# A change to a kernel

A Trainium2 kernel in raw Bass. Each change is traced through the code before it is run; then its result is given, and at the end why.

## The inputs

From the reference program:

~~~python
D_MODEL = 1024
BATCH = 1
SEQ = 256
DEPTH = 2
HEAD_DIM = 64
RMS_EPS = 1e-6
Q_BLOCK = 128
SPARSE_Q_BLOCK = 64
MLA_HEADS = 8
MLA_NOPE = 64
MLA_ROPE = 32
MLA_QK = MLA_NOPE + MLA_ROPE
MLA_V = 64
MLA_Q_RANK = 768
MLA_KV_RANK = 256
ROPE_THETA = 10000.0
MOBA_HEADS = 4
MOBA_BLOCK = 256
MOBA_TOPK = 3
DSA_HEADS = 4
IDX_HEADS = 16
IDX_DIM = 32
DSA_TOPK = 256
D_FF = -(-8 * D_MODEL // (3 * 256)) * 256
IN_WIDTHS = (MLA_Q_RANK, MLA_KV_RANK, MLA_ROPE,
             3 * MOBA_HEADS * HEAD_DIM, 3 * DSA_HEADS * HEAD_DIM,
             IDX_HEADS * IDX_DIM, IDX_DIM, IDX_HEADS, 3 * D_MODEL)
N_IN = sum(IN_WIDTHS)
kernel_name = "hybrid_mla_moba_dsa_gated_block"
_drawn_inputs = setup_inputs
def setup_inputs(seed: int = 0) -> dict:
    key = jax.random.key(seed)
    ks = iter(jax.random.split(key, 32))
    L, D = DEPTH, D_MODEL
    def w(shape, fan_in):
        return jax.random.normal(next(ks), shape, jnp.float32) * fan_in ** -0.5
    def gain(n):
        return 1.0 + 0.02 * jax.random.normal(next(ks), (L, n), jnp.float32)
    return {
        "x": jax.random.normal(next(ks), (BATCH, SEQ, D), jnp.float32),
        "c": jax.random.normal(next(ks), (BATCH, D), jnp.float32),
        "w_ada": w((L, D, 6 * D), D),
        "b_ada": 0.02 * jax.random.normal(next(ks), (L, 6 * D), jnp.float32),
        "norm1": gain(D),
        "w_in": w((L, D, N_IN), D),
        "g_cq": gain(MLA_Q_RANK),
        "w_uq": w((L, MLA_Q_RANK, MLA_HEADS * MLA_QK), MLA_Q_RANK),
        "g_ckv": gain(MLA_KV_RANK),
        "w_ukv": w((L, MLA_KV_RANK, MLA_HEADS * (MLA_NOPE + MLA_V)), MLA_KV_RANK),
        "qn_mla": gain(MLA_QK),
        "kn_mla": gain(MLA_QK),
        "qn_moba": gain(HEAD_DIM),
        "kn_moba": gain(HEAD_DIM),
        "qn_dsa": gain(HEAD_DIM),
        "kn_dsa": gain(HEAD_DIM),
        "w_br_a": w((L, MLA_HEADS * MLA_V, D), MLA_HEADS * MLA_V),
        "w_br_b": w((L, MOBA_HEADS * HEAD_DIM, D), MOBA_HEADS * HEAD_DIM),
        "w_br_c": w((L, DSA_HEADS * HEAD_DIM, D), DSA_HEADS * HEAD_DIM),
        "w_out": w((L, D, D), D),
        "norm2": gain(D),
        "w_gu": w((L, D, 2 * D_FF), D),
        "w_down": w((L, D_FF, D), D_FF),
    }
def setup_inputs(seed=0):
    import zlib
    import numpy as np
    out = dict(_drawn_inputs(seed))
    spreads = {}
    factors = {'g_cq': 8.0,
     'g_ckv': 7.176,
     'qn_mla': 8.0,
     'kn_mla': 8.0,
     'qn_moba': 8.0,
     'kn_moba': 7.447,
     'qn_dsa': 8.0,
     'kn_dsa': 8.0}
    for name, (base, spread) in spreads.items():
        noise = np.random.default_rng([zlib.crc32(name.encode()), seed]).standard_normal(out[name].shape)
        drawn = base * np.exp(spread * noise) if base else spread * noise
        out[name] = __import__('jax').numpy.asarray(drawn.astype(out[name].dtype))
    for name, factor in factors.items():
        out[name] = (out[name] * factor).astype(out[name].dtype)
    return out
~~~

## The kernel

This version passes the check below. Parts that the changes do not touch are left out, as marked.

~~~python
from contextlib import ExitStack
import numpy as np
import concourse.bass as bass
from concourse import mybir
F32 = mybir.dt.float32
F32R = mybir.dt.float32r
ALU = mybir.AluOpType
ACT = mybir.ActivationFunctionType
AX_X = mybir.AxisListType.X
P = 128
D = 1024
T = 256
DEPTH = 2
KT = D // P
TT = T // P
HD = 64
EPS = 1e-6
ROPE_THETA = 10000.0
A_HEADS, A_NOPE, A_ROPE, A_QK, A_V = 8, 64, 32, 96, 64
Q_RANK, KV_RANK = 768, 256
B_HEADS = C_HEADS = 4
IDX_HEADS, IDX_DIM = 16, 32
N_KEEP = min(256, T // 4)
D_FF = -(-8 * D // (3 * 256)) * 256
# ... lines 25 to 31 left out
C_G = C_IW + IDX_HEADS
C_BV = C_B + 2 * B_HEADS * HD
C_CV = C_C + 2 * C_HEADS * HD
RING = 3
SLAB = 2048
PA, PB = 2048, C_G - 2048
CB = PB // 3
FG = D_FF // 256
S_A = 0
S_B = S_A + KT
# ... lines 42 to 46 left out
S_OUT = S_BR + 4
S_FF = S_OUT + 4
S_DOWN0 = S_FF + 4
S_PAIR = S_DOWN0 + 1
NS = S_PAIR + 3 * (FG - 2) + 1
# ... lines 52 to 57 left out
SH1, SC1, G1, SH2, SC2, G2 = (KT * j for j in range(6))
ADA = [(SH1 + c, SC1 + c) for c in range(KT)] + [(G1 + c, G1 + c + 1) for c in range(0, KT, 2)] \
# ... lines 60 to 71 stand in the diff
K_COS = K_ND + P + T
K_SIN = K_COS + TT * A_ROPE
K_FAC = K_SIN + TT * A_ROPE
K_ALL = K_FAC + 2 * TT * 2 * B_HEADS
# ... lines 76 to 82 left out
        at = tok * P
# ... lines 84 to 98 left out
        self.sem, self.per_layer = sem, per_layer
    def at(self, l, n):
        return l * self.per_layer + n
class Chain:
    def __init__(self, eng, event):
        self.eng, self.event, self.n = eng, event, 0
# ... lines 105 to 120 left out
HEADS = [("b", h) for h in range(B_HEADS)] + [("a", h) for h in range(A_HEADS)] + [("c", h) for h in range(C_HEADS)]
NH = len(HEADS)
# ... lines 123 to 128 left out
NORM_BANKS = ((6, 7), (2, 3))
def build(nc, x, c, ada, slabs, vec, gain_rows, const, out):
    with ExitStack() as ctx:
        def sb(name, shape, dt=F32):
            return ctx.enter_context(nc.sbuf_tensor(name, shape, dt))
        def event(name, per_layer):
            return Event(ctx.enter_context(nc.semaphore(name)), per_layer)
        raw = sb("raw", [P, RING, SLAB])
        w_hi = sb("w_hi", [P, RING, SLAB], F32R)
        w_lo = sb("w_lo", [P, RING, SLAB], F32R)
        x_t = sb("x_t", [P, KT, T])
        h_hi = sb("h_hi", [P, KT, T], F32R)
        h_lo = sb("h_lo", [P, KT, T], F32R)
        proj = sb("proj", [P, TT, C_G])
# ... lines 143 to 145 left out
        kz_t = sb("kz_t", [P, 8, T])
        acc = sb("acc", [P, 3072])
        ikz = sb("ikz", [P, 4, T])
        score = sb("score", [P, P + T])
        sel_nd = sb("sel_nd", [P, P + T])
        konst = sb("konst", [P, K_ALL])
        gains = sb("gains", [P, N_GAIN])
        cols = sb("cols", [P, DEPTH, ROWS])
        mod = sb("mod", [P, DEPTH, 48])
        coef = sb("coef", [P, DEPTH, 16])
        cond = sb("cond", [P, D])
        ones = sb("ones", [P, 2])
        rstd = sb("rstd", [P, T])
        small = sb("small", [P, 64])
        eps = small[:, 0:1]
# ... lines 161 to 168 left out
        std_t = small[:, 8:10]
# ... lines 170 to 175 left out
        front_w = front[:, :, :].rearrange("p a b -> p (a b)")
# ... lines 177 to 192 left out
        glu_hi = [yh[:, 512 * i:512 * (i + 1)] for i in range(2)]
# ... lines 194 to 202 stand in the diff
        def gate(g):
            if g < 6:
                at = [C_IQ, 1024, C_C][g // 2]
# ... lines 206 to 216 stand in the diff
        raw_in = [event(f"raw_in{i}", 0) for i in range(RING)]
        gains_in = event("gains_in", 16)
# ... lines 219 to 235 stand in the diff
        pb_done = event("pb_done", 5)
# ... lines 237 to 239 left out
        ik_tp = event("ik_tp", 1)
        iqt_done = event("iqt_done", 2)
        ikz_done = event("ikz_done", 4)
# ... lines 243 to 269 left out
        scored = event("scored", NH)
# ... lines 271 to 276 left out
        pv_done = event("pv_done", NH)
# ... lines 278 to 296 left out
        def _(sp):
            def load(l, s):
                n = l * NS + s
                if n >= RING:
                    sp.wait_ge(lo_ready.sem, n - RING + 1)
                w = slab_words(s)
                sp.dma_start(raw[:, n % RING, 0:w], slabs[l, s, :, 0:w]).then_inc(raw_in[n % RING].sem, 16)
            def load_ada_pro(k):
# ... lines 305 to 311 stand in the diff
            load(0, 1)
            load_ada_pro(2)
            load(0, 2)
# ... lines 315 to 320 stand in the diff
                        if l:
                            sp.wait_ge(mqk_done.sem, mqk_done.at(l - 1, 2))
                        sp.dma_start(gains[:], gain_rows[l].partition_broadcast(P)).then_inc(gains_in.sem, 16)
                    load(l, s)
            for k in range(0, KT, 2):
                sp.wait_ge(x_done.sem, x_done.at(DEPTH - 1, 8 + k + 2))
                sp.dma_start(out[:, k * T:(k + 2) * T], x_t[:, k:k + 2, :].rearrange("p a t -> p (a t)"))\
                    .then_inc(out_stored.sem, 16)
# ... lines 329 to 355 stand in the diff
            def passes(b_out, st_hi, st_lo, mv_hi, mv_lo, start, stop):
                nc.tensor.matmul(b_out, st_hi, mv_hi, start=start, stop=False, skip_group_check=True)
# ... lines 358 to 364 left out
            def channel_slab(slot, tiles, first, final):
# ... lines 366 to 378 stand in the diff
                    last = nc.tensor.transpose(bank[NORM_BANKS[which][1]][:, t * P:(t + 1) * P], rs_rep[:, t, :], ident)
                last.then_inc(rs_tp.sem, 1)
            def gate_slab(l, g, tiles=(0, 1)):
                s = gate_slab_no(g)
                slot = slab(l, s)
# ... lines 384 to 390 left out
            def token_slab(l, s, n_k, k0, width, n_chunk, cw, b0, first, final):
                slot = slab(l, s)
                for t in range(TT):
                    for ch in range(n_chunk):
                        for kk in range(n_k):
# ... lines 396 to 401 left out
                            last = nc.tensor.matmul(o, a_hi, w_lo[:, slot, at:at + cw], start=False,
                                                    stop=(final and kk == n_k - 1))
# ... lines 404 to 414 stand in the diff
                        hh, hl = h_hi[:, k, t * P:(t + 1) * P], h_lo[:, k, t * P:(t + 1) * P]
# ... lines 416 to 422 stand in the diff
                                last.then_inc(pa_done.sem, 1)
                    last.then_inc(slab_used.sem, 1)
                for k in range(KT):
                    slot = slab(l, S_B + k)
                    for t in range(TT):
                        hh, hl = h_hi[:, k, t * P:(t + 1) * P], h_lo[:, k, t * P:(t + 1) * P]
                        for cc in range(3):
                            if k == 0:
                                pe.wait_ge(chunk_out.sem, chunk_out.at(l, 3 * t + cc + 1))
                            wh, wl = w_hi[:, slot, CB * cc:CB * (cc + 1)], w_lo[:, slot, CB * cc:CB * (cc + 1)]
# ... lines 433 to 549 left out
                for hf in range(2):
# ... lines 551 to 560 left out
                    slot = slab(l, s)
                    branch(slot, banks[0], 0, 0, 4).then_inc(slab_used.sem, 1)
                    slot = slab(l, s + 1)
# ... lines 564 to 568 left out
                for o in range(4):
# ... lines 570 to 573 left out
                    slot = slab(l, S_OUT + o)
                    hi, lo = [h_hi[:, 4 * kh + k, :] for k in range(4)], [h_lo[:, 4 * kh + k, :] for k in range(4)]
                    for m in range(4):
                        last = channel_tile(slot, bank[(6, 0)[ch] + m // 2][:, (m % 2) * T:(m % 2 + 1) * T], m * P,
                                            [512 * k for k in range(4)], hi, lo, m % 2 == 0, kh == 0, kh == 1)
                        if m == 3:
                            last.then_inc(slab_used.sem, 1)
                        elif kh and m == 1:
                            last.then_inc(xo_done.sem, 1)
# ... lines 583 to 592 stand in the diff
                    pe.wait_ge(glu_done.sem, glu_done.at(l, i - 1))
                    for kg in range(2):
                        slot = slab(l, gu_slab(i, kg))
                        hi, lo = [h_hi[:, 4 * kg + k, :] for k in range(4)], [h_lo[:, 4 * kg + k, :] for k in range(4)]
                        channel_slab(slot, [(bank[4 + 2 * par + e][:, m * T:(m + 1) * T], 256 * e + m * P,
                                             [512 * k for k in range(4)], hi, lo, m == 0)
                                            for e in range(2) for m in range(2)],
                                     kg == 0, kg == 1).then_inc(slab_used.sem, 1)
                def gate_up_tiles(slot, k, i):
                    for e in range(2):
                        for m in range(2):
                            col = 1024 * (k % 2) + 512 * i + 256 * e + m * P
# ... lines 605 to 608 left out
                def down(i):
                    par = i % 2
                    slot = slab(l, down_slab(i))
# ... lines 612 to 614 left out
                    for m in range(KT):
                        last = channel_tile(slot, bank[m // 2][:, (m % 2) * T:(m % 2 + 1) * T], m * P, [0, D], hi, lo,
                                            m % 2 == 0, i == 0, i == FG - 1)
# ... lines 618 to 625 stand in the diff
                    for k in (2 * q, 2 * q + 1):
                        pe.wait_ge(hlo_done.sem, hlo_done.at(l, KT + k + 1))
                        gate_up_tiles(slot, k, 0)
                        last = gate_up_tiles(slot, k, 1)
                    last.then_inc(slab_used.sem, 1)
                slots = [slab(l, S_FF + 2), slab(l, S_FF + 3)]
                for i in range(2):
                    for k in range(4, KT):
# ... lines 634 to 636 left out
                        if i == 1 and k % 2:
                            last.then_inc(slab_used.sem, 1)
# ... lines 639 to 641 left out
                for i in range(2, FG):
                    gate_up(i)
# ... lines 644 to 659 stand in the diff
            def hi(l, s):
                n, w = l * NS + s, slab_words(s)
                act.wait_ge(raw_in[n % RING].sem, 16 * (n // RING + 1))
                if n >= RING:
# ... lines 664 to 691 stand in the diff
                nc.scalar.activation(gate(g), bank[gate_bank(g)][:, :], ACT.Tanh, scale=0.5).then_inc(gate_out.sem, 1)
            def pass_a_out(l, n):
                if n < 7:
                    act.wait_ge(pa_done.sem, pa_done.at(l, n + 1))
                else:
                    act.wait_ge(slab_used.sem, slab_used.at(l, S_A + KT))
                at = PB + 512 * (n % 4)
                nc.scalar.activation(proj[:, n // 4, at:at + 512], bank[n][:, :], ACT.Copy).then_inc(chunk_out.sem, 1)
            def pass_b_out(l, n):
                if n < 5:
                    act.wait_ge(pb_done.sem, pb_done.at(l, n + 1))
                else:
                    act.wait_ge(slab_used.sem, slab_used.at(l, S_B + KT))
                at = CB * (n % 3)
# ... lines 706 to 722 stand in the diff
                hi(l, S_B + 1)
# ... lines 724 to 729 left out
                for j in range(2):
                    nc.scalar.activation(iq_t[:, 2 * j:2 * j + 2, :].rearrange("p a t -> p (a t)"), bank[6 + j][:, :],
                                         ACT.Copy).then_inc(iqt_done.sem, 1)
# ... lines 733 to 737 left out
                for n in range(6):
# ... lines 739 to 744 stand in the diff
                            act.wait_ge(cq_ss.sem, cq_ss.at(l, t + 1))
# ... lines 746 to 749 left out
                for k in range(KT):
                    nc.scalar.activation(y_hi[:, k, :], bank[k // 2][:, (k % 2) * T:(k % 2 + 1) * T], ACT.Copy,
                                         scale=cols[:, l, R_GQ + k:R_GQ + k + 1]).then_inc(cq_hi.sem, 1)
# ... lines 753 to 759 left out
                for m, n in ((0, Q_RANK), (1, KV_RANK)):
                    nc.scalar.activation(ssc[:, 2 * m:2 * m + 2], ssc[:, 2 * m:2 * m + 2], ACT.Sqrt, bias=eps,
                                         scale=1.0 / n).then_inc(cq_std.sem, 1)
# ... lines 763 to 773 left out
                for t in range(TT):
                    for ch in range(2):
                        at = t * Q_RANK + 384 * ch
                        nc.scalar.activation(q_a[:, at:at + 384], bank[2 * t + ch][:, 0:384], ACT.Copy,
                                             scale=ssc[:, t:t + 1]).then_inc(uq_out.sem, 1)
# ... lines 779 to 822 left out
                def expo(n):
# ... lines 824 to 826 left out
                    for t, (c0, c1) in enumerate(((0, P), (P, P + T))):
                        nc.scalar.activation(p_sb[n % 4][:, c0:c1], p_sb[n % 4][:, c0:c1], ACT.Exp,
                                             bias=negmax[n % 2][:, t:t + 1], scale=slope,
# ... lines 830 to 847 left out
                for hf in range(2):
                    for m in range(2):
                        hi(l, S_BR + 2 + 2 * hf + m)
                    for q in range(2):
                        act.wait_ge(m_done.sem, m_done.at(l, 2 * hf + q + 1))
                        k = 4 * hf + 2 * q
                        nc.scalar.activation(h_hi[:, k:k + 2, :].rearrange("p a t -> p (a t)"),
                                             merged(hf)[:, 512 * q:512 * (q + 1)], ACT.Copy, scale=0.5)\
# ... lines 856 to 866 stand in the diff
                    if i == 0:
                        act.wait_ge(gu_first.sem, gu_first.at(l, 1))
                    else:
                        act.wait_ge(slab_used.sem, slab_used.at(l, (S_FF + 3 if i == 1 else gu_slab(i, 1)) + 1))
                    nc.scalar.activation(silu_g[par], bank[4 + 2 * par][:, :], ACT.Silu).then_inc(silu_done.sem, 1)
                    act.wait_ge(glu_done.sem, glu_done.at(l, i + 1))
                    nc.scalar.activation(glu_hi[par], glu[par], ACT.Copy).then_inc(glu_hi_done.sem, 1)
# ... lines 874 to 886 left out
                hi(l, down_slab(FG - 1))
# ... lines 888 to 899 stand in the diff
                nc.vector.tensor_tensor(w_lo[:, n % RING, 0:w], raw[:, n % RING, 0:w], w_hi[:, n % RING, 0:w],
                                        ALU.subtract).then_inc(lo_ready.sem, 1)
            def ada_sum(place, l, tile):
                for e, col in enumerate(ADA[tile]):
                    w = place[:, D * e:D * (e + 1)]
                    ins = nc.vector.tensor_tensor_reduce(w, w, cond[:], 1.0, cols[:, l, col:col + 1], ALU.mult, ALU.add,
                                                         mod[:, l, col:col + 1])
                ins.then_inc(ada_used.sem, 1)
            state = {"ada": 0}
# ... lines 909 to 916 stand in the diff
                at, row = (SC2, R_N2) if which else (SC1, R_N1)
# ... lines 918 to 920 left out
            def norm_rs(l, which):
# ... lines 922 to 968 stand in the diff
                                          proj[:, t, C_IK:C_IK + IDX_DIM].unsqueeze(1).to_broadcast([P, 4, IDX_DIM]))\
                        .then_inc(ikrep_done.sem, 1)
# ... lines 971 to 982 stand in the diff
                    nc.vector.tensor_copy(ikz[q, r, :], bank[6][q, 0:T]).then_inc(ikz_done.sem, 1)
# ... lines 984 to 989 stand in the diff
                    nc.vector.scalar_tensor_tensor(out=y_lo[:, k, :], in0=bank[k // 2][:, (k % 2) * T:(k % 2 + 1) * T],
# ... lines 991 to 996 stand in the diff
                        .then_inc(pss_done.sem, 1)
                pair_sums(0, ss16)
# ... lines 999 to 1004 stand in the diff
                sin = konst[:, K_SIN:K_SIN + TT * A_ROPE].rearrange("p (t d) -> p t d", t=TT)
# ... lines 1006 to 1011 left out
                link(nc.vector.tensor_tensor(krw[:, :, half:], kr[:, :, 0:half], sin[:, :, half:], ALU.mult))
# ... lines 1013 to 1018 stand in the diff
                    v = proj[:, :, base:base + 512].rearrange("p t (g d) -> p t g d", d=HD)
# ... lines 1020 to 1135 left out
                for n in range(NH + 5):
# ... lines 1137 to 1140 left out
                    if 5 <= n < NH + 4 and n % 2:
                        pair = (n - 5) // 2
                        dve.wait_ge(y_hi_done.sem, y_hi_done.at(l, pair + 1))
                        nc.vector.tensor_tensor(y_lo[:, PAIR_Y[pair], :], bank[2 + pair % 2][:, 0:T],
                                                y_hi[:, PAIR_Y[pair], :], ALU.subtract).then_inc(y_lo_done.sem, 1)
# ... lines 1146 to 1148 left out
                        if step < 16:
                            top_keys(step // 8, 1)
# ... lines 1151 to 1162 stand in the diff
                                                       scalar=1.0, in1=bank[banks[0] + q][:, :], op0=ALU.add,
                                                       op1=ALU.mult).then_inc(m_first.sem, 1)
                    dve.wait_ge(m_first.sem, m_first.at(l, 2 * hf + 2))
                    dve.wait_ge(slab_used.sem, slab_used.at(l, S_BR + 2 * hf + 2))
                    for q in range(2):
# ... lines 1168 to 1176 left out
                        nc.vector.tensor_tensor(m_, m_, dst[2], ALU.add).then_inc(m_done.sem, 1)
                    for q in range(2):
                        k = 4 * hf + 2 * q
                        dve.wait_ge(m_hi.sem, m_hi.at(l, 2 * hf + q + 1))
                        nc.vector.scalar_tensor_tensor(out=h_lo[:, k:k + 2, :].rearrange("p a t -> p (a t)"),
                                                       in0=merged(hf)[:, 512 * q:512 * (q + 1)], scalar=0.5,
                                                       in1=h_hi[:, k:k + 2, :].rearrange("p a t -> p (a t)"),
# ... lines 1184 to 1191 stand in the diff
                    if k == 4:
                        lo(l, S_FF + 1)
                    if k % 4 == 0:
                        dve.wait_ge(xo_done.sem, xo_done.at(l, k // 4 + 1))
                    elif k % 4 == 2:
                        dve.wait_ge(slab_used.sem, slab_used.at(l, S_OUT + 3 + k // 4))
# ... lines 1198 to 1203 left out
                def glu_step(i):
# ... lines 1205 to 1208 left out
                    dve.wait_ge(glu_hi_done.sem, glu_hi_done.at(l, i + 1))
                    nc.vector.tensor_tensor(glu_lo[par], glu[par], glu_hi[par], ALU.subtract)\
# ... lines 1211 to 1217 stand in the diff
                lo(l, S_FF + 3)
# ... lines 1219 to 1232 left out
                    ada_step(i)
# ... lines 1234 to 1242 stand in the diff
                        dve.wait_ge(slab_used.sem, slab_used.at(l, NS))
                    nc.vector.scalar_tensor_tensor(out=x_t[:, k, :], in0=bank[k // 2][:, (k % 2) * T:(k % 2 + 1) * T],
                                                   scalar=mod[:, l, G2 + k:G2 + k + 1], in1=x_t[:, k, :], op0=ALU.mult,
                                                   op1=ALU.add).then_inc(x_done.sem, 1)
# ... lines 1247 to 1284 left out
        for e, col in enumerate(cols):
# ... lines 1286 to 1309 left out
~~~

## The check

Each version is built for the chip and then run in the instruction-level simulator with its race detector on. The run must end, and the outputs must be finite and agree with the reference within bounds. A version can fail by a data race, a semaphore race, a deadlock, NaN or inf, wrong values, a read of memory that it has not written, or a refusal by the build. The simulator fills memory that was never written with NaN and refuses most reads of bytes that still belong to an earlier tile. The race detector takes semaphore waits and drains, with what follows from them, as order. Queue order serves between TensorE's matmuls and transposes, except in the row-tile case below; on another engine it does not order a compute instruction's write after an earlier compute instruction's read, whatever the distance. It also counts as data races, when nothing orders them, two engines on one PSUM bank and 32-partition quadrant, reads included; two matmuls from different row tiles of one tiling mode into one bank and quadrant; and two Pool instructions in which different Q7 cores both read or both write the same 16 partitions, the cores being counted from each operand's start partition. A wait on an engine's compute instruction covers its earlier compute instructions. Most reads of SBUF or PSUM bytes last written under another tensor's name are refused, padding included.

## Change 1, to the kernel above

~~~diff
--- before.py
+++ after.py
@@ -60,12 +60,12 @@
     + [(SH2 + c, SC2 + c) for c in range(KT)] + [(G2 + c, G2 + c + 1) for c in range(0, KT, 2)]
 A_P, A_B, A_W, A_F = 0, 8, 12, 20
 N_ADA = len(ADA)
-ADA_B = [(0, A_B + i) for i in range(4)]
-ADA_W = [(0, A_W + i) for i in range(8)]
-ADA_F = [(0, A_F + i) for i in range(4)] + [(1, A_P + i) for i in range(8)] + [(1, A_W + i) for i in range(8)]
-ADA_B1 = [(1, A_B + i) for i in range(4)]
-ADA_F1 = [(1, A_F + i) for i in range(4)]
-ADA_SEQ = ADA_B + ADA_W + ADA_F + ADA_B1 + ADA_F1
+ADA_SEQ = []
+for _l in range(DEPTH):
+    _tiles = [(_l, A_B + i) for i in range(12)]
+    ADA_SEQ += [(*_tiles[i], i % 3) for i in range(6)] + [(*_tiles[i], i % 2) for i in range(6, 12)]
+    _tiles = [(_l, A_F + i) for i in range(4)] + ([(_l + 1, A_P + i) for i in range(8)] if _l + 1 < DEPTH else [])
+    ADA_SEQ += [(*t, i % 3) for i, t in enumerate(_tiles)]
 K_ID = 0
 K_CM = K_ID + P
 K_ND = K_CM + P + T
@@ -194,9 +194,11 @@
         glu_lo = [yl[:, 512 * i:512 * (i + 1)] for i in range(2)]
         ada_pro = [front_w[:, 2048 * i:2048 * (i + 1)] for i in range(4)] \
             + [acc[:, 0:2048], proj[:, 0, 0:2048], proj[:, 1, 0:2048]]
-        ada_raw = [front_w[:, 2048 * i:2048 * (i + 1)] for i in range(2)]
-        norm_sq = [proj[:, 0, 2048 + T * i:2048 + T * (i + 1)] for i in range(4)]
+        ada_raw = [front_w[:, 2048 * i:2048 * (i + 1)] for i in range(2)] + [acc[:, 0:2048]]
+        norm_sq = [proj[:, i // 2, 2048 + 2 * T * (i % 2):2048 + 2 * T * (i % 2 + 1)] for i in range(4)]
         norm_x = [proj[:, 1, 2048 + T * i:2048 + T * (i + 1)] for i in range(4)]
+        norm_h = [proj[:, 0, 2048 + T * i:2048 + T * (i + 1)] for i in range(4)]
+        ones_row = sel_nd[0:1, T:T + P]
         rs_rep = sel_nd[:, 0:T].rearrange("p (t m) -> p t m", t=TT)
         def merged(hf):
             return proj[:, hf, 0:1024]
@@ -206,11 +208,13 @@
                 return proj[:, g % 2, at:at + 512]
             return own[:, (g - 6) * 512:(g - 5) * 512]
         bank = [ctx.enter_context(nc.psum_tensor(f"bank{i}", [P, 512], F32)) for i in range(8)]
-        x_in = event("x_in", 0)
+        x_in = [event(f"x_in{m}", 0) for m in range(2)]
         konst_in = event("konst_in", 0)
         vec_in = event("vec_in", 0)
         cond_in = event("cond_in", 0)
+        cond_row = event("cond_row", 0)
         cond_ok = event("cond_ok", 0)
+        ident_in = event("ident_in", 0)
         ones_ok = event("ones_ok", 0)
         zeros_ok = event("zeros_ok", 0)
         apro_in = [event(f"apro_in{i}", 0) for i in range(KT)]
@@ -219,17 +223,19 @@
         hi_ready = event("hi_ready", NS)
         lo_ready = event("lo_ready", NS)
         slab_used = event("slab_used", NS)
-        ada_in = [event(f"ada_in{i}", 0) for i in range(2)]
+        ada_in = [event(f"ada_in{i}", 0) for i in range(3)]
         ada_used = event("ada_used", 0)
         coef_done = event("coef_done", 2)
         x_done = event("x_done", 16)
-        sq_done = event("sq_done", 16)
-        ss_done = event("ss_done", 16)
+        sqv_done = event("sqv_done", 0)
+        sq_done = event("sq_done", 8)
+        ss_done = event("ss_done", 2)
         std_done = event("std_done", 2)
         rs_done = event("rs_done", 2)
         rs_tp = event("rs_tp", 2)
         rstd_done = event("rstd_done", 2)
-        hn_done = event("hn_done", 16)
+        xr_done = event("xr_done", 8)
+        hs_done = event("hs_done", 16)
         hhi_done = event("hhi_done", 16)
         hlo_done = event("hlo_done", 16)
         pa_done = event("pa_done", 7)
@@ -305,7 +311,10 @@
                 if k == 7:
                     sp.wait_ge(coef_done.sem, 1)
                 sp.dma_start(ada_pro[k % 7], ada[0, A_P + k]).then_inc(apro_in[k].sem, 16)
-            sp.dma_start(x_t[:, :, :].rearrange("p a t -> p (a t)"), x).then_inc(x_in.sem, 16)
+            sp.dma_start(cond[0:1, :], c.unsqueeze(0)).then_inc(cond_in.sem, 16)
+            for m in range(2):
+                sp.dma_start(x_t[:, 4 * m:4 * m + 4, :].rearrange("p a t -> p (a t)"),
+                             x[:, 4 * T * m:4 * T * (m + 1)]).then_inc(x_in[m].sem, 16)
             load_ada_pro(0)
             load(0, 0)
             load_ada_pro(1)
@@ -315,6 +324,7 @@
             for k in range(3, KT):
                 load_ada_pro(k)
                 load(0, k)
+            sp.dma_start(konst[:, P:], const[:, P:]).then_inc(konst_in.sem, 16)
             for l in range(DEPTH):
                 for s in range(KT if l == 0 else 0, NS):
                     if s == S_B:
@@ -329,27 +339,42 @@
             sp.wait_ge(out_stored.sem, 16 * KT // 2)
         @block.gpsimd
         def _(pool):
+            nc.gpsimd.memset(eps, EPS).then_inc(zeros_ok.sem, 1)
+            nc.gpsimd.memset(ones_row, 1.0).then_inc(ones_ok.sem, 1)
             nc.gpsimd.memset(ones[:], 1.0).then_inc(ones_ok.sem, 1)
-            nc.gpsimd.memset(eps, EPS).then_inc(zeros_ok.sem, 1)
             nc.gpsimd.memset(kz_t[:], 0.0).then_inc(zeros_ok.sem, 1)
             nc.gpsimd.memset(ikz[:], 0.0).then_inc(zeros_ok.sem, 1)
             def load_ada(n):
-                pool.wait_ge(ada_used.sem, KT + n - 1 if n > 1 else KT)
-                l, tile = ADA_SEQ[n]
-                pool.dma_start(ada_raw[n % 2], ada[l, tile]).then_inc(ada_in[n % 2].sem, 16)
+                l, tile, place = ADA_SEQ[n]
+                before = [i for i in range(n) if ADA_SEQ[i][2] == place]
+                pool.wait_ge(ada_used.sem, KT + (before[-1] + 1 if before else 0))
+                pool.dma_start(ada_raw[place], ada[l, tile]).then_inc(ada_in[place].sem, 16)
             n = 0
             for l in range(DEPTH):
-                for _ in range(4):
+                for _ in range(10):
                     load_ada(n)
                     n += 1
-                pool.wait_ge(scored.sem, scored.at(l, NH))
-                for _ in range(len(ADA_W) + len(ADA_F) if l == 0 else len(ADA_F1)):
+                pool.wait_ge(scored.sem, scored.at(l, B_HEADS + A_HEADS))
+                for _ in range(2):
+                    load_ada(n)
+                    n += 1
+                pool.wait_ge(pv_done.sem, pv_done.at(l, NH))
+                for _ in range(12 if l + 1 < DEPTH else 4):
                     load_ada(n)
                     n += 1
         @block.tensor
         def _(pe):
             pe.wait_ge(ones_ok.sem, 1)
-            pe.wait_ge(konst_in.sem, 16)
+            pe.wait_ge(cond_in.sem, 16)
+            for m in range(2):
+                last = nc.tensor.matmul(bank[m][:, :], ones_row, cond[0:1, 512 * m:512 * (m + 1)], start=True, stop=True)
+            last.then_inc(cond_row.sem, 1)
+            def busy(n):
+                for _ in range(n):
+                    nc.tensor.matmul(bank[2][:, 0:T], kz_t[:, 0, 0:P], kz_t[:, 0, :], start=True, stop=True)
+            pe.wait_ge(zeros_ok.sem, 2)
+            busy(5)
+            pe.wait_ge(ones_ok.sem, 2)
             def slab(l, s):
                 pe.wait_ge(lo_ready.sem, lo_ready.at(l, s + 1))
                 return (l * NS + s) % RING
@@ -366,13 +391,20 @@
                 for o, col, offs, act_hi, act_lo, opens in tiles:
                     last = channel_tile(slot, o, col, offs, act_hi, act_lo, opens, first, final)
                 return last
-            def norm_sum(l, which, k):
-                pe.wait_ge(sq_done.sem, sq_done.at(l, 8 * which + k + 1))
+            def norm_sum(l, which, p):
+                if l == 0 and which == 0 and p < 2:
+                    pe.wait_ge(sqv_done.sem, p + 1)
+                else:
+                    pe.wait_ge(sq_done.sem, sq_done.at(l, 4 * which + p - 1))
                 b = bank[NORM_BANKS[which][0]]
-                for t in range(TT):
-                    last = nc.tensor.matmul(b[:, t:t + 1], norm_sq[k % 4][:, t * P:(t + 1) * P], ones[:, 0:1],
-                                            start=(k == 0 and t == 0), stop=(k == KT - 1), skip_group_check=True)
-                last.then_inc(ss_done.sem, 1)
+                for kk in range(2):
+                    for t in range(TT):
+                        at = kk * T + t * P
+                        last = nc.tensor.matmul(b[:, t:t + 1], norm_sq[p][:, at:at + P], ones[:, 0:1],
+                                                start=(p == 0 and kk == 0 and t == 0), stop=(p == 3 and kk == 1),
+                                                skip_group_check=True)
+                if p == 3:
+                    last.then_inc(ss_done.sem, 1)
             def norm_spread(l, which):
                 pe.wait_ge(rs_done.sem, rs_done.at(l, which + 1))
                 for t in range(TT):
@@ -404,11 +436,31 @@
                 last.then_inc(slab_used.sem, 1)
             for l in range(DEPTH):
                 if l == 0:
-                    for k in range(KT):
-                        norm_sum(0, 0, k)
+                    for p in range(4):
+                        norm_sum(0, 0, p)
+                    busy(3)
+                    pe.wait_ge(ident_in.sem, 16)
                 norm_spread(l, 0)
+                if l == 0:
+                    busy(4)
                 pe.wait_ge(rstd_done.sem, rstd_done.at(l, 1))
                 for k in range(KT):
+                    if k == 0:
+                        pe.wait_ge(hi_ready.sem, hi_ready.at(l, S_A + 1))
+                        pe.wait_ge(hhi_done.sem, hhi_done.at(l, 1))
+                        slot = (l * NS + S_A) % RING
+                        tiles = [(bank[4 * t + cc][:, :], slice(t * P, (t + 1) * P), slice(512 * cc, 512 * (cc + 1)))
+                                 for t in range(TT) for cc in range(4)]
+                        for o, at, col in tiles:
+                            nc.tensor.matmul(o, h_hi[:, 0, at], w_hi[:, slot, col], start=True, stop=False)
+                        pe.wait_ge(hlo_done.sem, hlo_done.at(l, 1))
+                        for o, at, col in tiles:
+                            nc.tensor.matmul(o, h_lo[:, 0, at], w_hi[:, slot, col], start=False, stop=False)
+                        slab(l, S_A)
+                        for o, at, col in tiles:
+                            last = nc.tensor.matmul(o, h_hi[:, 0, at], w_lo[:, slot, col], start=False, stop=False)
+                        last.then_inc(slab_used.sem, 1)
+                        continue
                     slot = slab(l, S_A + k)
                     pe.wait_ge(hlo_done.sem, hlo_done.at(l, k + 1))
                     for t in range(TT):
@@ -416,7 +468,7 @@
                         for cc in range(4):
                             wh, wl = w_hi[:, slot, 512 * cc:512 * (cc + 1)], w_lo[:, slot, 512 * cc:512 * (cc + 1)]
                             o = bank[4 * t + cc][:, :]
-                            nc.tensor.matmul(o, hh, wh, start=(k == 0), stop=False)
+                            nc.tensor.matmul(o, hh, wh, start=False, stop=False)
                             nc.tensor.matmul(o, hl, wh, start=False, stop=False)
                             last = nc.tensor.matmul(o, hh, wl, start=False, stop=(k == KT - 1))
                             if k == KT - 1 and 4 * t + cc < 7:
@@ -583,10 +635,9 @@
                         if o == 3 and m in (1, 2):
                             if m == 1:
                                 pe.wait_ge(m_done.sem, m_done.at(l, 4))
-                            norm_sum(l, 1, 2 * m - 2)
-                            norm_sum(l, 1, 2 * m - 1)
-                for k in range(4, KT):
-                    norm_sum(l, 1, k)
+                            norm_sum(l, 1, m - 1)
+                for p in range(2, 4):
+                    norm_sum(l, 1, p)
                 norm_spread(l, 1)
                 def gate_up(i):
                     par = i % 2
@@ -618,8 +669,8 @@
                         if i == FG - 1 and m < KT - 1:
                             if m % 2:
                                 last.then_inc(xd_done.sem, 1)
-                            if l + 1 < DEPTH and m >= 3:
-                                norm_sum(l + 1, 0, m - 3)
+                            if l + 1 < DEPTH and m == 5:
+                                norm_sum(l + 1, 0, 0)
                     last.then_inc(slab_used.sem, 1)
                 for q in range(2):
                     slot = slab(l, S_FF + q)
@@ -644,16 +695,12 @@
                     down(i - 1)
                 down(FG - 1)
                 if l + 1 < DEPTH:
-                    for k in range(4, KT):
-                        norm_sum(l + 1, 0, k)
+                    for p in range(1, 4):
+                        norm_sum(l + 1, 0, p)
         @block.scalar
         def _(act):
             nc.scalar.dma_start(cols[:, :, :].rearrange("p l r -> p (l r)"), vec).then_inc(vec_in.sem, 16)
-            nc.scalar.dma_start(cond[:], c.partition_broadcast(P)).then_inc(cond_in.sem, 16)
-            nc.scalar.dma_start(konst[:], const).then_inc(konst_in.sem, 16)
-            act.wait_ge(cond_in.sem, 16)
-            nc.scalar.activation(cond[:], cond[:], ACT.Silu).then_inc(cond_ok.sem, 1)
-            act.wait_ge(zeros_ok.sem, 3)
+            nc.scalar.dma_start(konst[:, 0:P], const[:, 0:P]).then_inc(ident_in.sem, 16)
             link = Chain(act, act_chain)
             def table(func):
                 link(nc.scalar.activation(small[:, 7:8], eps, func))
@@ -664,28 +711,41 @@
                     act.wait_ge(slab_used.sem, n - RING + 1)
                 nc.scalar.activation(w_hi[:, n % RING, 0:w], raw[:, n % RING, 0:w], ACT.Copy).then_inc(hi_ready.sem, 1)
             def norm_squares(l, which):
-                table(ACT.Sqrt)
+                for p in range(4):
+                    if which:
+                        act.wait_ge(x_done.sem, x_done.at(l, 2 * p + 2))
+                    elif l:
+                        act.wait_ge(x_done.sem, x_done.at(l - 1, 8 + 2 * p + 2))
+                    elif p < 2:
+                        continue
+                    else:
+                        act.wait_ge(x_in[1].sem, 16)
+                    nc.scalar.activation(norm_sq[p], x_t[:, 2 * p:2 * p + 2, :].rearrange("p a t -> p (a t)"),
+                                         ACT.Square).then_inc(sq_done.sem, 1)
+            def norm_std(l, which):
+                act.wait_ge(ss_done.sem, ss_done.at(l, which + 1))
+                nc.scalar.activation(std_t, bank[NORM_BANKS[which][0]][:, 0:TT], ACT.Sqrt, bias=eps, scale=1.0 / D)\
+                    .then_inc(std_done.sem, 1)
+            def norm_scaled(l, which, k):
+                act.wait_ge(xr_done.sem, xr_done.at(l, 4 * which + k // 2 + 1))
+                if k >= 4:
+                    act.wait_ge(hlo_done.sem, hlo_done.at(l, KT * which + k - 3))
+                at = (SH2 if which else SH1) + k
+                nc.scalar.activation(norm_h[k % 4], norm_x[k % 4], ACT.Identity, bias=mod[:, l, at:at + 1],
+                                     scale=coef[:, l, 8 * which + k:8 * which + k + 1]).then_inc(hs_done.sem, 1)
+            def norm_hi(l, which, k):
+                act.wait_ge(hs_done.sem, hs_done.at(l, KT * which + k + 1))
+                nc.scalar.activation(h_hi[:, k, :], norm_h[k % 4], ACT.Copy).then_inc(hhi_done.sem, 1)
+            def norm_tiles(l, which):
+                norm_scaled(l, which, 0)
                 for k in range(KT):
-                    if which:
-                        act.wait_ge(x_done.sem, x_done.at(l, k + 1))
-                    elif l:
-                        act.wait_ge(x_done.sem, x_done.at(l - 1, 8 + k + 1))
-                    elif k == 0:
-                        act.wait_ge(x_in.sem, 16)
-                    if k >= 4:
-                        act.wait_ge(ss_done.sem, ss_done.at(l, 8 * which + k - 3))
-                    nc.scalar.activation(norm_sq[k % 4], x_t[:, k, :], ACT.Square).then_inc(sq_done.sem, 1)
-            def norm_scale(l, which):
-                sums, spread = NORM_BANKS[which]
-                act.wait_ge(ss_done.sem, ss_done.at(l, 8 * which + KT))
-                nc.scalar.activation(std_t, bank[sums][:, 0:TT], ACT.Sqrt, bias=eps, scale=1.0 / D)\
-                    .then_inc(std_done.sem, 1)
-                act.wait_ge(rs_tp.sem, rs_tp.at(l, which + 1))
-                nc.scalar.activation(rstd[:], bank[spread][:, 0:T], ACT.Copy).then_inc(rstd_done.sem, 1)
-            def norm_hi(l, which, k):
-                act.wait_ge(hn_done.sem, hn_done.at(l, KT * which + k + 1))
-                shift = mod[:, l, (SH2 if which else SH1) + k:(SH2 if which else SH1) + k + 1]
-                nc.scalar.activation(h_hi[:, k, :], norm_x[k % 4], ACT.Identity, bias=shift).then_inc(hhi_done.sem, 1)
+                    if k == 0:
+                        norm_hi(l, which, 0)
+                        norm_scaled(l, which, 1)
+                        continue
+                    if k + 1 < KT:
+                        norm_scaled(l, which, k + 1)
+                    norm_hi(l, which, k)
             def gate_act(l, g):
                 s = gate_slab_no(g)
                 act.wait_ge(slab_used.sem, slab_used.at(l, s + 1))
@@ -706,17 +766,25 @@
                 nc.scalar.activation(proj[:, n // 3, at:at + CB], bank[n][:, 0:CB], ACT.Copy).then_inc(chunk_out.sem, 1)
             for l in range(DEPTH):
                 if l == 0:
+                    act.wait_ge(zeros_ok.sem, 1)
+                    table(ACT.Silu)
+                    act.wait_ge(cond_row.sem, 1)
+                    for m in range(2):
+                        nc.scalar.activation(cond[:, 512 * m:512 * (m + 1)], bank[m][:, :], ACT.Silu)\
+                            .then_inc(cond_ok.sem, 1)
+                    table(ACT.Sqrt)
                     norm_squares(0, 0)
+                    norm_std(0, 0)
                     hi(0, S_A)
-                    norm_scale(0, 0)
-                    norm_hi(0, 0, 0)
-                    for k in range(1, KT):
-                        hi(0, S_A + k)
+                    for k in range(KT):
+                        act.wait_ge(coef_done.sem, k + 1)
+                        norm_scaled(0, 0, k)
                         norm_hi(0, 0, k)
+                        if k + 1 < KT:
+                            hi(0, S_A + k + 1)
                 else:
-                    norm_scale(l, 0)
-                    for k in range(KT):
-                        norm_hi(l, 0, k)
+                    norm_std(l, 0)
+                    norm_tiles(l, 0)
                     for k in range(2, KT):
                         hi(l, S_A + k)
                 hi(l, S_B)
@@ -739,6 +807,7 @@
                     pass_b_out(l, n)
                 hi(l, S_UQ)
                 act.wait_ge(chunk_out.sem, chunk_out.at(l, 14))
+                act.wait_ge(ada_used.sem, KT + (24 if l else 0) + 6)
                 for m, (c0, n) in enumerate(((0, Q_RANK), (Q_RANK, KV_RANK))):
                     for t in range(TT):
                         if m:
@@ -856,11 +925,11 @@
                             .then_inc(m_hi.sem, 1)
                 for s in range(S_OUT + 2, S_FF + 2):
                     hi(l, s)
+                table(ACT.Sqrt)
                 norm_squares(l, 1)
+                norm_std(l, 1)
                 hi(l, S_FF + 2)
-                norm_scale(l, 1)
-                for k in range(KT):
-                    norm_hi(l, 1, k)
+                norm_tiles(l, 1)
                 table(ACT.Silu)
                 def silu_glu(i):
                     par = i % 2
@@ -888,12 +957,19 @@
                 if l + 1 < DEPTH:
                     for k in range(2):
                         hi(l + 1, S_A + k)
+                    table(ACT.Sqrt)
                     norm_squares(l + 1, 0)
         @block.vector
         def _(dve):
             link = Chain(dve, dve_chain)
+            for p in range(2):
+                if p == 0:
+                    dve.wait_ge(x_in[0].sem, 16)
+                xs = x_t[:, 2 * p:2 * p + 2, :].rearrange("p a t -> p (a t)")
+                nc.vector.tensor_tensor(norm_sq[p], xs, xs, ALU.mult).then_inc(sqv_done.sem, 1)
+            dve.wait_ge(zeros_ok.sem, 3)
             dve.wait_ge(vec_in.sem, 16)
-            dve.wait_ge(cond_ok.sem, 1)
+            dve.wait_ge(cond_ok.sem, 2)
             def lo(l, s):
                 n, w = l * NS + s, slab_words(s)
                 dve.wait_ge(hi_ready.sem, n + 1)
@@ -909,8 +985,9 @@
             def ada_next(count=1):
                 for _ in range(count):
                     n = state["ada"]
-                    dve.wait_ge(ada_in[n % 2].sem, 16 * (n // 2 + 1))
-                    ada_sum(ada_raw[n % 2], *ADA_SEQ[n])
+                    l, tile, place = ADA_SEQ[n]
+                    dve.wait_ge(ada_in[place].sem, 16 * sum(t[2] == place for t in ADA_SEQ[:n + 1]))
+                    ada_sum(ada_raw[place], l, tile)
                     state["ada"] = n + 1
             def scale_coef(l, which, k0, n):
                 dve.wait_ge(ada_used.sem, KT + state["ada"] if l or which else k0 + 1)
@@ -922,47 +999,52 @@
                 dve.wait_ge(std_done.sem, std_done.at(l, which + 1))
                 link(nc.vector.reciprocal(rs_t, std_t))
                 nc.vector.tensor_copy(rs_rep, rs_t.unsqueeze(2).to_broadcast([P, TT, P])).then_inc(rs_done.sem, 1)
-            def norm_scaled(l, which, k):
-                if k == 0:
-                    dve.wait_ge(rstd_done.sem, rstd_done.at(l, which + 1))
-                if k >= 4:
-                    dve.wait_ge(hhi_done.sem, hhi_done.at(l, KT * which + k - 3))
-                nc.vector.scalar_tensor_tensor(out=norm_x[k % 4], in0=x_t[:, k, :],
-                                               scalar=coef[:, l, 8 * which + k:8 * which + k + 1], in1=rstd[:],
-                                               op0=ALU.mult, op1=ALU.mult).then_inc(hn_done.sem, 1)
+                dve.wait_ge(rs_tp.sem, rs_tp.at(l, which + 1))
+                nc.vector.tensor_copy(rstd[:], bank[NORM_BANKS[which][1]][:, 0:T]).then_inc(rstd_done.sem, 1)
+                dve.wait_ge(rstd_done.sem, rstd_done.at(l, which + 1))
+            def norm_by_token(l, which, p):
+                if p >= 2:
+                    dve.wait_ge(hs_done.sem, hs_done.at(l, KT * which + 2 * p - 2))
+                nc.vector.tensor_tensor(proj[:, 1, 2048 + 2 * T * (p % 2):2048 + 2 * T * (p % 2 + 1)]
+                                        .rearrange("p (a t) -> p a t", a=2), x_t[:, 2 * p:2 * p + 2, :],
+                                        rstd[:, :].unsqueeze(1).to_broadcast([P, 2, T]), ALU.mult)\
+                    .then_inc(xr_done.sem, 1)
             def norm_lo(l, which, k):
                 dve.wait_ge(hhi_done.sem, hhi_done.at(l, KT * which + k + 1))
-                at = (SH2 if which else SH1) + k
-                nc.vector.scalar_tensor_tensor(out=h_lo[:, k, :], in0=norm_x[k % 4], scalar=mod[:, l, at:at + 1],
-                                               in1=h_hi[:, k, :], op0=ALU.add, op1=ALU.subtract)\
+                nc.vector.tensor_tensor(h_lo[:, k, :], norm_h[k % 4], h_hi[:, k, :], ALU.subtract)\
                     .then_inc(hlo_done.sem, 1)
             def norm_tiles(l, which):
-                norm_scaled(l, which, 0)
+                norm_by_token(l, which, 0)
+                norm_by_token(l, which, 1)
                 for k in range(KT):
-                    if k + 1 < KT:
-                        norm_scaled(l, which, k + 1)
                     norm_lo(l, which, k)
+                    if k % 2 and k < 4:
+                        norm_by_token(l, which, 2 + k // 2)
+            dve.wait_ge(x_in[1].sem, 16)
             for l in range(DEPTH):
                 if l == 0:
                     for k in range(KT):
                         dve.wait_ge(apro_in[k].sem, 16)
                         ada_sum(ada_pro[k % 7], 0, A_P + k)
                         scale_coef(0, 0, k, 1)
+                        dve.sem_inc(coef_done.sem, 1)
                         if k == 0:
-                            dve.sem_inc(coef_done.sem, 1)
                             norm_rs(0, 0)
-                        norm_scaled(0, 0, k)
-                        if k != 1:
-                            lo(0, S_A + max(k - 1, 0))
+                            norm_by_token(0, 0, 0)
+                            norm_by_token(0, 0, 1)
+                        lo(0, S_A + k)
                         norm_lo(0, 0, k)
-                    lo(0, S_A + KT - 1)
+                        if k in (1, 3):
+                            norm_by_token(0, 0, 2 + k // 2)
                 else:
                     norm_rs(l, 0)
                     norm_tiles(l, 0)
                     for k in range(2, KT):
                         lo(l, S_A + k)
                 lo(l, S_B)
+                ada_next()
                 lo(l, S_B + 1)
+                ada_next()
                 dve.wait_ge(chunk_out.sem, chunk_out.at(l, 8))
                 for t in range(TT):
                     nc.vector.tensor_copy(ik_rep[:, t, :].rearrange("p (r d) -> p r d", r=4),
@@ -971,12 +1053,13 @@
                 lo(l, S_B + 2)
                 ada_next()
                 lo(l, S_B + 3)
+                ada_next()
                 lo(l, S_B + 4)
+                lo(l, S_B + 5)
                 ada_next()
-                lo(l, S_B + 5)
                 lo(l, S_B + 6)
+                lo(l, S_B + 7)
                 ada_next()
-                lo(l, S_B + 7)
                 dve.wait_ge(ik_tp.sem, ik_tp.at(l, 1))
                 for r in range(4):
                     q = slice(32 * r, 32 * r + 32)
@@ -984,6 +1067,7 @@
                 lo(l, S_GATE0)
                 ada_next()
                 lo(l, S_GATE0 + 1)
+                ada_next()
                 lo(l, S_UQ)
                 for k in range(KT):
                     dve.wait_ge(cq_hi.sem, cq_hi.at(l, 2 * (k // 2) + 2))
@@ -991,6 +1075,7 @@
                                                    scalar=cols[:, l, R_GQ + k:R_GQ + k + 1], in1=y_hi[:, k, :],
                                                    op0=ALU.mult, op1=ALU.subtract).then_inc(cq_lo.sem, 1)
                 lo(l, S_UQ + 1)
+                ada_next()
                 def pair_sums(kind, ss):
                     dve.wait_ge(psq_done.sem, psq_done.at(l, kind + 1))
                     nc.vector.tensor_reduce(ss, acc[:, 0:1024].rearrange("p (m d) -> p m d", d=HD), AX_X, ALU.add)\
@@ -999,6 +1084,7 @@
                 dve.wait_ge(cq_std.sem, cq_std.at(l, 2))
                 nc.vector.reciprocal(ssc, ssc).then_inc(cq_rstd.sem, 1)
                 dve.wait_ge(gains_in.sem, gains_in.at(l, 16))
+                dve.wait_ge(konst_in.sem, 16)
                 kr = proj[:, :, C_KR:C_KR + A_ROPE]
                 half = A_ROPE // 2
                 cos = konst[:, K_COS:K_COS + TT * A_ROPE].rearrange("p (t d) -> p t d", t=TT)
@@ -1013,6 +1099,7 @@
                 link(nc.vector.tensor_tensor(krr, krr, krw, ALU.add))
                 dve.sem_inc(kr_done.sem, 1)
                 lo(l, S_UQ + 2)
+                ada_next()
                 pair_sums(1, ss16b)
                 def pair_norm(kind, base, ss, g0, fac):
                     dve.wait_ge(pstd_done.sem, pstd_done.at(l, kind + 1))
@@ -1151,12 +1238,12 @@
                     if n == 11:
                         link(nc.vector.tensor_scalar(score[:], score[:], TAKEN / 2, NEG, ALU.is_ge, ALU.mult))
                         link(nc.vector.tensor_tensor(sel_nd[:], score[:], neg_dist, ALU.add))
+                    if n in (15, 17):
+                        ada_next()
                 for hf in range(2):
                     banks = BR_BANKS[hf]
                     for m in range(2):
                         lo(l, S_BR + 2 + 2 * hf + m)
-                    if l == 0:
-                        ada_next(2)
                     dve.wait_ge(slab_used.sem, slab_used.at(l, S_BR + 2 * hf + 1))
                     for q in range(2):
                         nc.vector.scalar_tensor_tensor(out=merged(hf)[:, 512 * q:512 * (q + 1)], in0=gate(2 * hf + q),
@@ -1184,8 +1271,6 @@
                                                        op0=ALU.mult, op1=ALU.subtract).then_inc(m_lo.sem, 1)
                 lo(l, S_OUT + 2)
                 lo(l, S_OUT + 3)
-                if l == 0:
-                    ada_next(4)
                 scale_coef(l, 1, 0, KT)
                 lo(l, S_FF)
                 for k in range(KT):
@@ -1211,7 +1296,7 @@
                         .then_inc(glu_lo_done.sem, 1)
                 def ada_step(i):
                     if l == 0:
-                        ada_next(2 if i < FG - 1 else 0)
+                        ada_next(2 if i == 5 else 1)
                     elif 2 <= i < 6:
                         ada_next()
                 lo(l, S_FF + 2)
@@ -1234,9 +1319,10 @@
                 lo(l, down_slab(FG - 1))
                 if l + 1 < DEPTH:
                     scale_coef(l + 1, 0, 0, KT)
-                    for k in range(2):
-                        lo(l + 1, S_A + k)
+                    lo(l + 1, S_A)
                 for k in range(KT):
+                    if l + 1 < DEPTH and k == 4:
+                        lo(l + 1, S_A + 1)
                     if k < KT - 2 and k % 2 == 0:
                         dve.wait_ge(xd_done.sem, xd_done.at(l, k // 2 + 1))
                     elif k == KT - 2:
~~~

### Trace

1. Hunks in order.
- `ADA_SEQ` becomes (layer, tile, place) tuples with three places.
- `ada_raw` gains `acc[:, 0:2048]`. `norm_sq` becomes four 512-wide pieces of proj. `norm_h` and `ones_row` are new.
- Events: `x_in` is split in two; `cond_row`, `ident_in`, `sqv_done`, `xr_done` and `hs_done` are new; counts of `sq_done` and `ss_done` shrink.
- SP: one row of c, x in halves, and `konst[:, P:]` later.
- Pool: memset order, and `load_ada` gated by place.
- PE: c is broadcast through banks 0 and 1, `busy` writes bank 2, `norm_sum` works on pairs, and pass A has its own k=0 form.
- ACT: Silu from PSUM, squares, std, `norm_scaled`, `norm_hi`, and an `ada_used` wait before acc is used.
- DVE: first two square pairs, rstd copy, `norm_by_token`, `norm_lo`, and `ada_next` moved.

2. Are the ada counts right? Per layer, 12 tiles come first (8..19), with places 0,1,2,0,1,2,0,1,0,1,0,1. Layer 0 then has 4+8 = 12 with i%3, and layer 1 has 4. Totals are 24 and 16. Pool loads 10+2+12 and 10+2+4. DVE calls follow B, B+1, B+2, B+3, B+5, B+7, GATE0, GATE0+1, UQ+1, UQ+2, which is 10; n=15 and 17 give 12. FG = 2816/256 = 11. The steps give 11+1 = 12 if i runs 0..10, and the old `if i < FG-1 else 0` shows that i=10 occurs. Layer 1 has i=2..5, four. The counts agree.

3. Place reuse: n=3 waits KT+1, and n=5 waits KT+3 (index 2). n=14 (acc) waits KT+6 and pv_done NH. n=24 waits KT+22. DVE's threshold is 16 times the loads of that place, and the next load of a place waits for its consumption, so no early count can fill it.

4. Is acc safe? Startup piece `ada_pro[4]` is consumed before KT. Tile 5 is consumed at ada_used KT+6, or KT+24+6 in layer 1, and ACT waits exactly that before its sums of squares. Later acc users before `pv_done`, and the users of front during UQ and the C heads, stand mostly in left-out lines. Tiles 8 to 11 now load into front where the old kernel loaded nothing until scored NH. Whether some alias of front is live there is not printed; this stays a residual risk.

5. Start of the chip work. Pool order is eps (zeros_ok 1), ones_row (ones_ok 1), ones (ones_ok 2), kz_t (zeros_ok 2), ikz (zeros_ok 3). PE waits ones_ok 1 and cond_in, then reads `ones_row` = sel_nd row 0, columns 256:384 of 384, against cond row 0: K=1, N=512, one bank each. `busy` waits zeros_ok 2, so kz_t is written. ACT waits cond_row before overwriting cond, so PE's reads are finished. DVE waits `cond_ok` 2. ACT's `table` needs only eps. DVE waits zeros_ok 3, and ACT later waits on DVE's coef_done, so ikz and kz_t remain ordered for both.

6. Bank conflicts here: banks 0 and 1 are read by ACT, and PE next writes them in pass A after rstd_done, which DVE raises after cond_ok 2. Bank 2 is touched by PE alone. Bank 6 (sums) is read by ACT before std_done; bank 7 is read by DVE before rstd_done. PE waits rstd_done before pass A. No overlap.

7. konst: identity columns arrive under `ident_in`, waited before the first transpose. Columns from P up arrive under `konst_in`; the first printed reader, cos, follows `dve.wait_ge(konst_in.sem, 16)`. Masks are used in the head loop after that DVE wait. The DMA is issued after load(0,7), which needs lo_ready 5, so nothing waits in a circle.

8. `sq_done`: layer 0 which=0 gives 2, which=1 gives 4, total 6; layer 1 adds 8. Waits: l=0 p=2 → 1; which=1 p=0 → 3; l=1 p=0 → 7; l=1 which=1 p=0 → 11. Each is the count right after the matching square. ss_done is one per norm, at(l, which+1). Sound.

9. Do norm buffers clash? `norm_sq[2]`, `norm_sq[3]` and `norm_x` share proj[:,1,2048:3072]. DVE writes norm_x after rs_tp, behind std_done and ss_done, so PE has read the squares. norm_h shares proj[:,0,...], and ACT writes it after ss_done. By-token p=2 waits hs_done 2 and p=3 waits 4: the two tiles replaced were read. norm_scaled k=4 waits hlo_done 1, and that DVE read waited hhi_done 1, so both readers of norm_h[0] are finished. Pass A evacuation waits pa_done, behind hlo 8 and hhi 8.

10. rstd is rewritten by DVE over its own earlier reads. The earlier norm_lo waited hhi_done, ACT had waited hs_done and xr_done 4, so the reads completed before. `dve.wait_ge(rstd_done...)` orders the new read.

11. coef and mod read by ACT: in layer 0 it waits coef_done k+1. scale_coef waits ada_used k+1, which covers the shift column. Its closing line is left out, but the old DVE read of coef directly behind it needed completion too, so the `sem_inc` follows a finished write. For other norms, xr_done comes after scale_coef.

12. Deadlock in layer 0? DVE k=0: norm_rs, by-token 0 and 1, lo(0), norm_lo(0) on hhi 1. ACT k=0 has hi(0), scaled, hi, then hi(1). DVE k=3 needs hi(3), which needs slab_used 1; PE k=0 needs lo_ready 1 and hlo 1, both done. ACT k=4 needs xr 3 (from DVE k=1), and k=6 needs xr 4 (k=3). SP's load_ada_pro(7) needs coef_done 1, and load(0,6) needs lo_ready 4 from DVE k=3. It flows.

13. Other norms: ACT scaled(6) precedes hi(5) and needs xr 4; DVE issues that after lo(3) and hs 4, which ACT has passed. No cycle. At the last down, m==5 needs x_done for k=0,1, hence xd_done 1 from m=1. ACT first runs hi(l+1,S_A+1), needing slab_used NS-1, given by the slab before down(10). DVE does lo(l+1,S_A) first, which needs hi at slab_used NS-2. Fine.

14. Pass A k=0: `start=True` once in each of eight banks, then `start=False` everywhere. The three products match the old ones, in another order. w_hi is covered by hi_ready, w_lo by `slab(l, S_A)`. k>=1 keeps stop at k=7. For l=1, banks 0 to 3 were read by DVE before the norm that hhi_done follows.

15. Values: norm_h = x·rstd·coef + shift, h_hi its rounding, h_lo the remainder; the same mathematics. DVE reads bank 7 or 3 with one PSUM input, which is legal. G1, SC2 and SH2 tiles are complete by n=17, before scale_coef(l, 1); P and G2 tiles by the steps.

16. Weighing: every printed new hand-off closes. The riskiest new access is the acc place, closed on the early side by `act.wait_ge(ada_used.sem, KT + (24 if l else 0) + 6)` and on the late side by the pv_done wait. What could still fail is a data race of the ada DMA with an unseen alias of front or acc. The forecast is a pass.

Verdict before the run: it passes the check (chance of passing: 75 in 100).

### Result

The version passed the check. It also gave the right result on a Trainium2 chip.

## Why change 1 passed

A near version failed with a data race:

~~~text
RaceCondition: Single-core race (core 0)
WRITE(ikz) without proper synchronization with prior op WRITE(ikz) which is Pool instruction #9, but this WRITE is only synchronized with Pool instructions through #8.
Prior Instruction I-372 :  PL Memset out=[dt.float32@ikz_set:[[1024, 128], [1, 1024]]] mode=Const constant=0  update:S[zeros_ok]++1
Current Instruction I-8876 : DVE TensorCopy wait:S[ik_tp]>=1 out=[dt.float32@ikz_set:[[1024, 32], [1, 256]]] in=[dt.float32@bank6_set:[[512, 32], [1, 256]]]  update:S[ikz_done]++1
~~~

From that version to this one:

~~~diff
--- before.py
+++ after.py
@@ -968,4 +968,5 @@
                 xs = x_t[:, 2 * p:2 * p + 2, :].rearrange("p a t -> p (a t)")
                 nc.vector.tensor_tensor(norm_sq[p], xs, xs, ALU.mult).then_inc(sqv_done.sem, 1)
+            dve.wait_ge(zeros_ok.sem, 3)
             dve.wait_ge(vec_in.sem, 16)
             dve.wait_ge(cond_ok.sem, 2)
~~~

The rewrite drops ACT's `act.wait_ge(zeros_ok.sem, 3)`. ACT now waits only for `zeros_ok` 1 (`eps`), and PE for 2 (`kz_t`). The memset of `ikz` is the third `zeros_ok` increment, and Pool's earlier steps do not cover it. DVE later writes the same bytes: `nc.vector.tensor_copy(ikz[q, r, :], bank[6][q, 0:T])`. The line that keeps this ordered is `dve.wait_ge(zeros_ok.sem, 3)` at the head of the vector block.

The near version differs by that line alone. Its message pairs Pool's Memset I-372, `ikz`, Pool instruction #9, with DVE's TensorCopy I-8876, and says the latter is synchronised only through #8. The printed order of memsets makes #8 the memset of `kz_t`, which PE's wait for `zeros_ok` 2 covers. The copy's own wait, `ik_tp`, passes on no more than that. DVE's waits on `ada_in` follow DMAs that Pool issues after the memset, yet they did not cover it either: issue order is not completion.

The rule comes from the check and the message: two engines' writes of the same bytes need a semaphore path from the completion of the first. The Trainium skill's architecture page agrees that engines run in parallel and synchronise only through semaphores.

In the passing kernel before the change, ACT's wait for 3, handed on through its later increments, gave the order.

The trace in hindsight. Step 5 decided it: it lists `ikz` as `zeros_ok` 3 and notes that DVE waits for 3. It did not mention that ACT's old wait for 3 was gone, which makes this line the only cover.

Step 4 says "Tiles 8 to 11 now load into front where the old kernel loaded nothing until scored NH". Its "Tile 5" shows that it counts entries of `ADA_SEQ`, and for entries 8 to 11 the sentence holds, but it is incomplete. The entries newly loaded before that point are 4 to 11: entries 4, 6 and 7 also go to `front`, and entry 5 goes to `acc`.

Step 4 rested on left-out lines for the aliases of `front` and `acc`, and step 11 for the end of `scale_coef`. The pass settles both doubts for the checker, and the chip result was right. Step 16 ranked `acc` as the riskiest place; the run of the near version shows `ikz`.

To carry over. When a startup rewrite lowers or removes one engine's wait on a shared initialisation semaphore, list each memset by its increment number and check that every later reader and writer of those bytes, on any engine, is still ordered after that memset's completion by semaphore waits or drains, with what follows from them.
